# A change to a kernel

A Trainium2 kernel in raw Bass. Each change is traced through the code before it is run; then its result is given, and at the end why.

## The inputs

From the reference program:

~~~python
D_MODEL = 1024
BATCH = 1
SEQ = 256
DEPTH = 1
HEAD_DIM = 64
DILATED_GROUPS = ((128, 1), (512, 4), (2048, 16))
N_DIL = len(DILATED_GROUPS)
HEADS_PER_GROUP = 8
N_ATTN_HEADS = N_DIL * HEADS_PER_GROUP
ATTN_WIDTH = N_ATTN_HEADS * HEAD_DIM
ATTN_OUT_WIDTH = HEADS_PER_GROUP * HEAD_DIM
ATTN_BLOCK = 128
N_REL_BUCKETS = 32
REL_MAX_DISTANCE = 2048
D_INNER = 2 * D_MODEL
SSM_HEAD_DIM = 64
N_SSM_HEADS = D_INNER // SSM_HEAD_DIM
N_SSM_GROUPS = 4
HEADS_PER_SSM_GROUP = N_SSM_HEADS // N_SSM_GROUPS
D_STATE = 128
CONV_WIDTH = 4
SSD_CHUNK = 128
XBC_WIDTH = D_INNER + 2 * N_SSM_GROUPS * D_STATE
N_BRANCHES = 2
D_FF = -(-8 * D_MODEL // (3 * 256)) * 256
IN_PROJ_WIDTH = 3 * ATTN_WIDTH + D_INNER + XBC_WIDTH + N_SSM_HEADS + N_BRANCHES * D_MODEL
EPS = 1e-6
DEPTH_2 = 2
GRID_W = 64
CTX_LEN = 256
Q_BLOCK = 128
D_FF_2 = 2816
N_MOD = 9
ROPE_BASE = 10000.0
NEG = -1e30
A_HEADS = 8
A_KV_HEADS = 2
A_WINDOW = 128
B_HEADS = 4
B_V_DIM = 2 * HEAD_DIM
C_HEADS = 8
C_V = 64
def setup_inputs(seed=0):
    out = dict(first_inputs(seed))
    for name, value in second_inputs(seed + 1).items():
        if name != "x":
            out[name + "_2"] = value
    return out
def setup_inputs(seed=0):
    import zlib
    import numpy as np
    out = dict(_drawn_inputs(seed))
    spreads = {}
    factors = {'norm1_w': 3.155,
     'conv_b': 3.896,
     'ssm_norm_w': 5.359,
     'norm2_w': 4.305,
     'final_norm_w': 2.841,
     'a_q_norm_2': 8.0,
     'a_k_norm_2': 8.0,
     'a_sink_2': 8.0,
     'b_q_norm_2': 8.0,
     'b_k_norm_2': 8.0,
     'b_lambda_q1_2': 64.0,
     'b_lambda_k1_2': 64.0,
     'b_lambda_q2_2': 8.0,
     'b_lambda_k2_2': 8.0,
     'b_sub_norm_2': 6.444,
     'c_q_a_norm_2': 8.0,
     'c_kv_a_norm_2': 8.0,
     'c_w_uq_2': 3.077,
     'c_q_nope_norm_2': 8.0,
     'c_q_rope_norm_2': 8.0,
     'c_k_nope_norm_2': 8.0,
     'c_k_rope_norm_2': 8.0,
     'd_q_norm_2': 27.624,
     'd_k_norm_2': 30.631,
     'd_rpb_2': 41.036}
    for name, (base, spread) in spreads.items():
        noise = np.random.default_rng([zlib.crc32(name.encode()), seed]).standard_normal(out[name].shape)
        drawn = base * np.exp(spread * noise) if base else spread * noise
        out[name] = jnp.asarray(drawn.astype(out[name].dtype))
    for name, factor in factors.items():
        out[name] = (out[name] * factor).astype(out[name].dtype)
    return out
~~~

## The kernel

This version passes the check below. Parts that the changes do not touch are left out, as marked.

~~~python
from contextlib import ExitStack
import numpy as np
import concourse.bass as bass
from concourse import mybir
ALU = mybir.AluOpType
ACT = mybir.ActivationFunctionType
F32 = mybir.dt.float32
F32R = mybir.dt.float32r
AX = mybir.AxisListType
P = 128
S = 256
NT = S // P
D = 1024
KD = D // P
# ... lines 15 to 32 left out
FF = 2816
KF = FF // P
NMOD = 9
LAYERS = 2
CT = 8
SLOT = CT * P
RING = 6
LEAD = 3
BANKS = 3
SIDE = 4
# ... lines 43 to 50 left out
GRID_W, WIN_COLS, WIN_ROWS = 64, 16, 8
# ... lines 52 to 75 left out
def shape_constants():
# ... lines 77 to 89 left out
    first = np.clip(col - WIN_COLS // 2, 0, GRID_W - WIN_COLS)
    inside = (col[None] >= first[:, None]) & (col[None] < first[:, None] + WIN_COLS)
    parts = {
# ... lines 93 to 101 left out
    where, at = {}, 0
# ... lines 103 to 117 left out
class Steps:
    def __init__(self, engine, sem):
        self.engine, self.sem, self.done = engine, sem, 0
    def __call__(self, instruction):
        instruction.then_inc(self.sem, 1)
        self.done += 1
        self.engine.wait_ge(self.sem, self.done)
def woven(tracks):
    steps = []
    for n, (stages, a, b) in enumerate(tracks):
        mine = [(stage, i) for stage in stages for i in range(stage.n)]
        steps += [(a + (b - a) * (j + 0.5) / len(mine), n, j, *step) for j, step in enumerate(mine)]
    return [(stage, i) for _, _, _, stage, i in sorted(steps, key=lambda s: s[:3])]
def build(nc, W, consts, where, out):
    with ExitStack() as ctx:
        def sb(name, *free):
            return ctx.enter_context(nc.sbuf_tensor(name, [P, *free], F32))
        def sem(name):
            return ctx.enter_context(nc.semaphore(name))
        def raw_hi_lo(name, *free):
            start = -(-nc.sbuf_base // 32) * 32
            raw = sb(name + "_raw", *free)
            hi_at[name] = -(-nc.sbuf_base // 32) * 32
            hi = ctx.enter_context(nc.sbuf_tensor(name + "_hi", [P, *free], F32R))
            return raw, hi, nc.alloc_sbuf_tensor_at(name + "_lo", [P, *free], F32R, offset=start)
        hi_at = {}
        arena_at = -(-nc.sbuf_base // 32) * 32
        arena = ctx.enter_context(nc.sbuf_tensor("arena", [P, ARENA], F32))
        def at(start, *free):
            n = int(np.prod(free))
            assert start + n <= ARENA
            names = " ".join("abc"[:len(free)])
            return arena[:, start:start + n] if len(free) == 1 else arena[:, start:start + n].rearrange(
                f"p ({names}) -> p {names}", **dict(zip("abc", free)))
# ... lines 152 to 159 stand in the diff
        cols = sb("cols", N_COLS)
        rowv = sb("rowv", N_ROWV)
        mod = sb("mod", LAYERS * NMOD * KD, 2)
        small = sb("small", 704)
        rstd = sb("rstd", 2 * S)
        squares = sb("squares", 2, 2 * S)
        cond = sb("cond", KD, 32)
# ... lines 167 to 172 stand in the diff
        def col(name, k=0, n=1):
            a = COLS[name][0] + k
            return cols[:, a:a + n]
        def row(name):
            a, n = ROWV[name]
            return rowv[:, a:a + n]
        ident = C("ident")
        ones = C("upper")[:, P:2 * P]
        landed = [sem(f"weights_landed_{s}") for s in range(RING)]
        hi_ready, lo_ready, used = sem("weights_hi_ready"), sem("weights_lo_ready"), sem("weights_used")
        evac_act, evac_dve = sem("banks_read_by_scalar"), sem("banks_read_by_vector")
        stage_end = sem("stage_end")
        cols_in, const_in, rel_in, tokens_in, ctx_in = (
            sem(n + "_landed") for n in ("columns", "constants", "rel_table", "tokens", "context"))
        bias_in, bias_rows = sem("bias_landed"), sem("bias_rows_ready")
        squares_summed, norm_sum, norm_av, norm_vv, normed_ready = (
            sem("norm_" + n) for n in ("squares_summed", "sum_ready", "scalar_done", "vector_done", "tile_ready"))
        hid_hi, hid_ready = sem("hidden_hi_ready"), sem("hidden_lo_ready")
        merged_raw, merged_hi, merged_ready = (sem("merged_" + n) for n in ("sum_ready", "hi_ready", "lo_ready"))
        act_step, dve_step = sem("act_step"), sem("dve_step")
        mod_landed = [sem(f"mod_landed_{s}") for s in range(MOD_RING)]
        mod_used, mod_rows, mod_turned, mod_read = (
            sem("mod_" + n) for n in ("chunk_used", "rows_copied", "rows_turned", "columns_read"))
        cond_zero, cond_in = sem("cond_zeroed"), sem("cond_ready")
        mm, av, vv = sem("tensor_ready"), sem("scalar_ready"), sem("vector_ready")
        out_done = sem("output_written")
        at_scores, at_read, at_max, at_exp, at_probs, at_turned, at_copied, at_pv, at_out = (
            sem("attn_" + n) for n in ("scores_ready", "scores_read", "max_ready", "exp_ready", "probs_ready",
                                       "probs_turned", "turned_copied", "values_ready", "values_read"))
        block = ctx.enter_context(nc.Block())
# ... lines 203 to 209 stand in the diff
        scratch_rel = nc.dram_tensor("scratch_rel", (NG * HG, TOEP), F32, kind="Internal").ap()
        scratch_rpb = nc.dram_tensor("scratch_rpb", (8 * RPB_R, RPB_PAD), F32, kind="Internal").ap()
        class Stage:
            n = 1
            def sync(self, sp, i): pass
            def tensor(self, pe, i): pass
            def scalar(self, act, step, i): pass
            def vector(self, dve, step, i): pass
        chunk_at = []
        def load_chunk(sp, c):
            if c < len(chunk_at):
                weights, k, size = chunk_at[c]
                if c >= RING:
                    sp.wait_ge(used, c - RING + 1)
                sp.dma_start(w_raw[:, c % RING, 0:size], weights[k]).then_inc(landed[c % RING], 16)
        def split_hi(act, c):
            if c < len(chunk_at):
                a = slice(0, chunk_at[c][2])
                act.wait_ge(landed[c % RING], 16 * (c // RING + 1))
                se.copy(w_hi[:, c % RING, a], w_raw[:, c % RING, a]).then_inc(hi_ready, 1)
        def split_lo(dve, c):
            if c < len(chunk_at):
                a = slice(0, chunk_at[c][2])
                dve.wait_ge(hi_ready, c + 1)
                ve.tensor_tensor(w_lo[:, c % RING, a], w_raw[:, c % RING, a], w_hi[:, c % RING, a].bitcast(F32),
                                 ALU.subtract).then_inc(lo_ready, 1)
        bank_free = []
        class Stream(Stage):
# ... lines 238 to 246 left out
            def bank(self, g):
                return (self.group + g) % BANKS
            def wait_bank(self, pe, g):
                if self.group + g >= BANKS:
                    pe.wait_ge(*bank_free[self.group + g - BANKS])
# ... lines 252 to 256 left out
            def vector(self, dve, step, i):
                split_lo(dve, self.first + i + LEAD)
                self.evac_vector(dve, step, i)
            def evac_scalar(self, act, step, i): pass
            def evac_vector(self, dve, step, i): pass
            def product(self, out, c, weight_cols, weight_is_moving, x_hi, x_lo, start, stop):
                hi, lo = w_hi[:, c % RING, weight_cols], w_lo[:, c % RING, weight_cols]
                for n, (w, x) in enumerate(((hi, x_hi), (hi, x_lo), (lo, x_hi))):
                    a, b = (x, w) if weight_is_moving else (w, x)
                    last = te.matmul(out, a, b, start=start and n == 0, stop=stop and n == 2)
                return last
        class LinearF(Stream):
            def __init__(self, weights, k_tiles, blocks, x, a, dest, func=ACT.Copy, scale=None, evacs=None):
                self.place(weights)
                self.k_tiles, self.blocks, self.x, self.a = k_tiles, blocks, x, a
# ... lines 272 to 277 stand in the diff
                for q in range(CT * i, CT * (i + 1)):
                    b, k = divmod(q, self.k_tiles)
                    if k == 0:
                        self.wait_bank(pe, b)
# ... lines 282 to 287 stand in the diff
                last.then_inc(used, 1)
            def ended(self, i):
                return [b for b in range(self.blocks) if ((b + 1) * self.k_tiles - 1) // CT == i]
            def sums(self, b):
                return psum[:, self.bank(b), 0:self.w]
            def evac_scalar(self, act, step, i):
                for b in self.ended(i):
                    act.wait_ge(used, self.first + i + 1)
                    se.activation(self.dest[:, b, :], self.sums(b), self.func,
                                  scale=self.scale(b) if self.scale else 1.0).then_inc(evac_act, 1)
        class LinearT(Stream):
            def __init__(self, weights, k_tiles, width, x, tiles, dest, func=ACT.Copy):
                self.place(weights)
                self.k_tiles, self.width, self.x, self.tiles = k_tiles, width, x, tiles
                self.dest, self.func = dest, func
                self.each = self.size // width
                self.per = k_tiles // self.each
                self.groups(["evac_act"] * (len(tiles) * self.n // self.per))
            def tensor(self, pe, i):
# ... lines 307 to 320 left out
                last.then_inc(used, 1)
            def evac_scalar(self, act, step, i):
                b, part = divmod(i, self.per)
                if part == self.per - 1:
                    act.wait_ge(used, self.first + i + 1)
                    for n, t in enumerate(self.tiles):
                        g = b * len(self.tiles) + n
                        se.activation(self.dest[:, t, b * self.width:(b + 1) * self.width],
                                      psum[:, self.bank(g), 0:self.width], self.func).then_inc(evac_act, 1)
        class IntoResid(LinearF):
            def __init__(self, weights, k_tiles, x, a, gate, sums=True):
                super().__init__(weights, k_tiles, KD, x, a, None, evacs=["evac_dve"] * KD)
                self.gate, self.sums_squares = gate, sums
                self.read0 = counts["evac_dve"] - KD
                if sums:
                    self.summed = take("sums", 1) + 1
            def evac_scalar(self, act, step, i): pass
            def evac_vector(self, dve, step, i):
# ... lines 339 to 345 stand in the diff
                        at0 = self.a.start
                        for side in range(at0 // S, self.a.stop // S):
                            mine = slice(side * S, (side + 1) * S)
                            m = (layer * NMOD + which) * KD + k
                            last = ve.scalar_tensor_tensor(
                                out=resid[:, k, mine], in0=psum[:, self.bank(k), side * S - at0:(side + 1) * S - at0],
                                scalar=mod[:, m, side:side + 1], in1=resid[:, k, mine], op0=ALU.mult, op1=ALU.add)
                    last.then_inc(evac_dve, 1)
                    if self.sums_squares:
                        dve.wait_ge(evac_dve, self.read0 + k + 1)
                        total, sq = squares[:, 0, self.a], squares[:, 1, self.a]
# ... lines 357 to 366 left out
        class Norm(Stage):
            def __init__(self, a, gain, shift, into=None, squares_at=None):
                self.a, self.gain, self.shift = a, gain, shift
                self.in_place, self.squares_at = into is not None, squares_at
                self.sides = range(a.start // S, a.stop // S)
                n_sq = KD if squares_at is not None else 0
                self.sum0, self.vv0 = take("norm_sum", 1), take("norm_vv", 1 + KD)
                self.av0 = take("norm_av", n_sq + 1 + (0 if self.in_place else KD))
                self.rms0 = self.av0 + n_sq
                self.summed = counts["sums"]
                self.normed0 = None if self.in_place else take("normed", KD)
                self.have = lambda k: []
# ... lines 379 to 414 left out
            def vector(self, dve, step, i):
# ... lines 416 to 421 left out
                for k in range(KD + 1):
# ... lines 423 to 429 left out
                    if k >= 1 and not self.in_place:
                        dve.wait_ge(norm_av, self.rms0 + 1 + k)
                        hi, lo, raw = normed[0][:, k - 1], normed[1][:, k - 1], normed_raw[:, k - 1]
                        if self.shift is None:
                            last = ve.tensor_tensor(lo[:, self.a], raw[:, self.a], hi[:, self.a].bitcast(F32),
                                                    ALU.subtract)
                        else:
                            for side in self.sides:
                                a = slice(side * S, (side + 1) * S)
                                last = ve.scalar_tensor_tensor(
                                    out=lo[:, a], in0=raw[:, a], scalar=self.shift(k - 1, side),
                                    in1=hi[:, a].bitcast(F32), op0=ALU.add, op1=ALU.subtract)
                        last.then_inc(normed_ready, 1)
        def modulated(layer, shift, scale, a, squares_at=None):
            return Norm(a, lambda k, s: mod[:, (layer * NMOD + scale) * KD + k, s:s + 1],
                        lambda k, s: mod[:, (layer * NMOD + shift) * KD + k, s:s + 1], squares_at=squares_at)
        class FfnUp(LinearF):
            def __init__(self, weights, tiles, a, pair):
# ... lines 448 to 460 stand in the diff
                    else:
                        act.wait_ge(*bank_free[self.group + b])
# ... lines 463 to 473 stand in the diff
            return [t[index] for t in pair]
        TOK, CTX, ALL = slice(0, S), slice(S, 2 * S), slice(0, 2 * S)
        conv = at(0, KI, S)
        ssm_hi, ssm_lo = split_at("ssm", (4096, 0), KI, S)
        z1 = at(4096, KI, S)
        qk1 = at(8192, 24, S)
        conv_bc = at(14336, 2 * SG, S)
        v1 = at(14336, NT, AW)
        xdt = at(17408, NT, DI)
        cb = at(21504, SG, 384)
        decay = at(23040, 3, 2, 384)
# ... lines 485 to 497 left out
        merged = split_at("merged", (2048, 4096), KD, S)
# ... lines 499 to 539 left out
        class Modulation(Stage):
            def __init__(self, layer, ring, after=None):
                self.layer, self.ring, self.after = layer, ring, after
                self.n = MOD_ROUNDS * (KD + 1) + 1
                self.first = layer * MOD_ROUNDS
            def at(self, i):
                r, k = divmod(i, KD + 1)
                return self.first + r, k - 1
# ... lines 548 to 584 left out
            def scalar(self, act, step, i):
                r, k = self.at(i)
                if k == KD - 1:
# ... lines 588 to 590 left out
                    se.copy(mod_rows_sb[:, r % 2, :], psum[:, MOD_BANK, 0:MOD_W]).then_inc(mod_rows, 1)
            def vector(self, dve, step, i):
                r, k = self.at(i)
                nb = MOD_W // P
                if k < 0 and i > 0:
# ... lines 596 to 600 left out
                    ve.tensor_tensor(new, src, bias.to_broadcast([P, nb, 4, 2]), ALU.add).then_inc(mod_read, 1)
# ... lines 602 to 610 left out
        rel_mm = sem("rel_rows_ready")
        class RelRows(Stage):
# ... lines 613 to 622 left out
            def vector(self, dve, step, i):
# ... lines 624 to 626 left out
                ve.tensor_tensor(rel_rows[0:NG * HG, :], psum[0:NG * HG, SIDE, 0:TOEP],
                                 rel_tables[0:NG * HG, 1, :], ALU.add).then_inc(bias_rows, 1)
        conv_first, conv_ready = sem("conv_last_tap_ready"), sem("conv_block_ready")
        class Conv(LinearF):
            def __init__(self):
                super().__init__(W["w_x"], KD, KX, normed, TOK, None, evacs=["evac_dve"] * KX)
            def block(self, b):
                return conv_bc[:, b, :] if b < 2 * SG else conv[:, b - 2 * SG, :]
            def silu(self, act, b):
                act.wait_ge(*bank_free[self.group + b])
                y = self.block(b)
                se.activation(y, y, ACT.Silu).then_inc(conv_ready, 1)
            def evac_scalar(self, act, step, i):
                act.wait_ge(used, self.first + i + 1)
                se.activation(self.block(i), self.sums(i), ACT.Identity, bias=col("conv_b", i),
                              scale=col("conv_w", (CONV - 1) * KX + i)).then_inc(conv_first, 1)
                if i >= 2:
                    self.silu(act, i - 2)
            def evac_vector(self, dve, step, i):
                dve.wait_ge(conv_first, i + 1)
                for w in range(CONV - 1):
                    late = CONV - 1 - w
                    y = self.block(i)[:, late:S]
                    last = ve.scalar_tensor_tensor(out=y, in0=self.sums(i)[:, 0:S - late],
                                                   scalar=col("conv_w", w * KX + i), in1=y,
                                                   op0=ALU.mult, op1=ALU.add)
                    if w < CONV - 2:
                        step(last)
                last.then_inc(evac_dve, 1)
        class ConvEnd(Stage):
            def __init__(self, stage):
                self.stage = stage
# ... lines 659 to 661 left out
        dt_abs, dt_soft, dta_ready, la_sums, la_ready = (
            sem("dt_" + n) for n in ("bias_added", "softplus_ready", "decay_ready", "sums_ready", "sums_read"))
        cb_mm, cb_ready, x_turned, xdt_ready = sem("cb_ready"), sem("cb_masked"), sem("x_turned"), sem("xdt_ready")
        class DtChain(Stage):
            n = 2
            def __init__(self, stage):
                self.stage = stage
# ... lines 669 to 684 left out
            def vector(self, dve, step, i):
                if i == 0:
                    dve.wait_ge(*bank_free[self.stage.group + 1])
                    step(ve.tensor_tensor(dt_raw, dt_raw, row("dt_bias").rearrange("p (o h) -> p o h", o=1)
                                          .to_broadcast([P, NT, SH]), ALU.add))
                    raw = dt_raw.rearrange("p t h -> p (t h)")
# ... lines 691 to 742 left out
        scan_sums, scan_read, scan_exp, scan_masked, scan_y, scan_out = (
            sem("scan_" + n) for n in ("sums_ready", "sums_read", "exp_ready", "masked_ready", "y_ready", "y_read"))
        class Scan(Stage):
            n = SH // 2 + 2
            def tensor(self, pe, i):
# ... lines 748 to 759 left out
                if p >= 0:
# ... lines 761 to 763 left out
                    bank = SIDE + 2 + p % 2
# ... lines 765 to 804 left out
        gate_z, gated, gate_sq, gate_sum, gate_ms, gate_rstd, gate_raw, gate_hi, ssm_ready = (
            sem("gate_" + n) for n in ("silu_ready", "product_ready", "squares_ready", "squares_summed", "mean_ready",
                                       "rstd_ready", "normed_ready", "hi_ready", "lo_ready"))
        class Gating(Stage):
            n = 2 * SG + 1
            each = GW // P
            def __init__(self, z):
                self.z = z
# ... lines 813 to 823 left out
            def scalar(self, act, step, i):
                if i == 0:
                    act.wait_ge(*bank_free[self.z.group + self.z.blocks - 1])
                    for g in range(SG):
                        z = z1[:, self.of(g), :]
                        se.activation(z, z, ACT.Silu).then_inc(gate_z, 1)
# ... lines 830 to 834 left out
                if i == SG:
                    for half in range(2):
                        act.wait_ge(gate_ms, half + 1)
# ... lines 838 to 840 left out
                if i > SG:
                    g = i - SG - 1
                    act.wait_ge(gate_raw, g + 1)
                    se.copy(ssm_hi[:, self.of(g), :], conv[:, self.of(g), :]).then_inc(gate_hi, 1)
            def vector(self, dve, step, i):
# ... lines 846 to 851 left out
                if i == SG:
                    for half in range(2):
                        dve.wait_ge(gate_sum, 2 * half + 2)
# ... lines 855 to 857 left out
                if i > SG:
# ... lines 859 to 867 left out
                    ve.tensor_tensor(ssm_lo[:, self.of(g), :], conv[:, self.of(g), :],
                                     ssm_hi[:, self.of(g), :].bitcast(F32), ALU.subtract).then_inc(ssm_ready, 1)
# ... lines 870 to 875 left out
        rel_turned, rel_ready = sem("rel_bias_mirrored"), sem("rel_bias_ready")
# ... lines 877 to 896 left out
        class Attention1(Stage):
            n = NT * HG + 2
            def __init__(self):
                self.stat = small[:, 128:128 + 12].rearrange("p (b n) -> p b n", b=3)
# ... lines 901 to 996 left out
        class BranchGate(LinearF):
            def __init__(self, weights, dest, nth):
                super().__init__(weights, KD, KD, normed, TOK, dest)
                self.nth = nth
            def evac_scalar(self, act, step, i):
                super().evac_scalar(act, step, i)
                if i == self.n - 1:
                    act.wait_ge(*bank_free[self.group + KD - 1])
                    se.activation(self.dest, self.dest, ACT.Sigmoid).then_inc(gate_done, 1)
        class SsmBranch(LinearF):
            def __init__(self):
                super().__init__(W["w_ssm_branch"], KI, KD, (ssm_hi, ssm_lo), TOK, None, evacs=["evac_dve"] * KD)
                self.ready = lambda k: (ssm_ready, k // Gating.each + 1)
            def evac_scalar(self, act, step, i): pass
            def evac_vector(self, dve, step, i):
                for b in self.ended(i):
                    dve.wait_ge(gate_done, 1)
                    dve.wait_ge(used, self.first + i + 1)
                    ve.tensor_tensor(gate_ssm[:, b, :], self.sums(b), gate_ssm[:, b, :], ALU.mult
                                     ).then_inc(evac_dve, 1)
        class AttnBranch(LinearF):
            def __init__(self):
                super().__init__(W["w_attn_branch"], 4, KD, attn1, TOK, None, evacs=["evac_dve"] * KD)
                self.x = [t[:, 0:4, CTX] for t in normed]
                self.ready = lambda k: (a1_ready, 2)
            def evac_scalar(self, act, step, i):
                for b in self.ended(i):
                    act.wait_ge(merged_raw, b + 1)
                    se.copy(merged[0][:, b, :], merged_f32[:, b, :]).then_inc(merged_hi, 1)
            def evac_vector(self, dve, step, i):
# ... lines 1027 to 1043 left out
        class Map:
            def __init__(self, scores, biases, sink=None, minus_sink=None):
                self.scores, self.biases, self.sink, self.minus_sink = scores, biases, sink, minus_sink
                self.width = sum(n for n, _ in biases)
                self.plain = all(bias is None for _, bias in biases)
        class Unit:
            def __init__(self, maps, values, out, scale, lam=None):
                self.maps, self.values, self.out, self.scale, self.lam = maps, values, out, scale, lam
        class Attention(Stage):
            def __init__(self, units, space):
                self.units = units
                self.base = take("units", len(units))
                w = max(max(sum(m.width for m in u.maps), 128) for u in units)
                self.s = space[:, 0:3 * w].rearrange("p (b n) -> p b n", b=3)
                tiles = max(len(u.values) for u in units)
                self.turned = space[:, 3 * w:3 * w + tiles * P]
                self.stat = small[:, 128:128 + 48].rearrange("p (b n) -> p b n", b=3)
# ... lines 1061 to 1080 left out
            def scores(self, pe, u):
                for n, m in enumerate(self.units[u].maps):
                    at = 0
                    for q, keys in m.scores:
                        width = keys.shape[1]
                        bank, off = divmod((2 * (u % 2) + n) * 512 + at, 512)
# ... lines 1087 to 1110 left out
            def vector(self, dve, step, i):
                for u in range(len(self.units) + 2):
# ... lines 1113 to 1136 left out
                    if u >= 2:
# ... lines 1138 to 1141 left out
                        else:
                            hi, lo = unit.out
# ... lines 1144 to 1146 left out
            def plain_maximum(self, dve, u):
                unit, stat, k = self.units[u], self.stat[:, u % 3, :], len(self.units[u].maps)
                bank, width, sink = 2 * (u % 2), unit.maps[0].width, unit.maps[0].sink
# ... lines 1150 to 1186 left out
        class Only(Stage):
            def __init__(self, engine, program):
                setter = {"tensor": 0, "scalar": 1, "vector": 2}[engine]
                self.which, self.program = setter, program
# ... lines 1191 to 1199 left out
        class Mirror(Stage):
            def __init__(self, flat, mirror, loads, mask=None):
                self.flat, self.mirror, self.loads, self.mask = flat, mirror, loads, mask
                self.banks = flat.shape[1] // 512
                self.mm0, self.vv0 = take("mm", self.banks), take("vv", self.banks)
                self.landed = take("bias", 16 * len(loads)) + 16 * len(loads)
# ... lines 1206 to 1222 left out
        class Turn(Stage):
            def __init__(self, tiles, evac, lo=None):
                self.tiles, self.evac, self.lo, self.each = tiles, evac, lo, 4
                self.banks = -(-len(tiles) // self.each)
                self.mm0, self.av0 = take("mm", self.banks), take("av", self.banks)
# ... lines 1228 to 1244 left out
        class HeadNorm(Stage):
            def __init__(self, items, space):
                self.items = items
                self.av0, self.vv0 = take("av", len(items) + 1), take("vv", 1)
                self.squares, self.stats, at, st = [], [], 0, 576
                for _, tiles, heads, width, *_ in items:
                    self.squares.append(space[:, at:at + tiles * heads * width])
                    self.stats.append(small[:, st:st + tiles * heads])
                    at, st = at + tiles * heads * width, st + tiles * heads
                assert st <= 700 and at <= space.shape[1]
                self.all_stats = small[:, 576:st]
# ... lines 1256 to 1318 left out
        hn_sq, hn_ms, hn_rstd, hn_done = (
            sem("heads_" + n) for n in ("squares_ready", "mean_ready", "rstd_ready", "normed"))
        class HeadItem:
            def __init__(self, x, heads, width, needs, to=None, gain=None, turn=None):
                self.x, self.heads, self.width, self.needs = x, heads, width, needs
                self.to, self.gain, self.turn = to if to is not None else x, gain, turn
        class HeadNorms(Stage):
            def __init__(self, items, space):
                self.items, self.n = items, len(items) + 2
                self.base = take("heads", len(items))
                self.space = space
                self.stat = small[:, 576:576 + 24].rearrange("p (b n) -> p b n", b=3)
# ... lines 1331 to 1336 left out
            def scalar(self, act, step, i):
# ... lines 1338 to 1343 left out
                if 1 <= i <= len(self.items):
                    _, stat = self.slot(i - 1)
# ... lines 1346 to 1357 left out
            def apply(self, dve, step, j):
# ... lines 1359 to 1380 left out
                ve.tensor_tensor(it.to, it.x, rot, ALU.add).then_inc(hn_done, 1)
        tables_ready = sem("rotation_tables_ready")
        class GainTables(Stage):
            def __init__(self, gains, cos, sin, width, tables):
                self.gains, self.cos, self.sin, self.width, self.tables = gains, cos, sin, width, tables
# ... lines 1386 to 1397 left out
        tn_mm, tn_hi, tn_done = sem("turned_ready"), sem("turned_hi_copied"), sem("turned_copied")
        class TurnItem:
            def __init__(self, tiles, needs, out, scale=1.0, pair=False):
                self.tiles, self.needs, self.out, self.scale, self.pair = tiles, needs, out, scale, pair
        class Turns(Stage):
            def __init__(self, items):
                self.items, self.n = items, len(items)
                self.base = take("turns", len(items))
                self.hi0 = take("turned_hi", sum(it.pair for it in items))
# ... lines 1407 to 1420 left out
            def scalar(self, act, step, i):
# ... lines 1422 to 1427 left out
                se.activation(out, src, ACT.Copy, scale=it.scale).then_inc(tn_hi if it.pair else tn_done, 1)
            def vector(self, dve, step, i):
                it = self.items[i]
                if it.pair:
                    dve.wait_ge(tn_hi, self.hi0 + sum(a.pair for a in self.items[:i]) + 1)
                    hi, lo = it.out
# ... lines 1434 to 1436 left out
                    ve.scalar_tensor_tensor(out=lo, in0=src, scalar=it.scale, in1=hi.bitcast(F32),
                                            op0=ALU.mult, op1=ALU.subtract).then_inc(tn_done, 1)
        aa_scores, aa_max, aa_exp, aa_probs, aa_turned, aa_copied, aa_copied2, aa_pv, aa_out = (
            sem("pair_" + n) for n in ("scores_ready", "max_ready", "exp_ready", "probs_ready", "probs_turned",
                                       "turned_copied", "second_turned_copied", "values_ready", "values_read"))
        class Pair:
            def __init__(self, maps, bias, values, out, needs=(), minus_sink=None, lam=None):
                self.maps, self.bias, self.values, self.out = maps, bias, values, out
                self.needs, self.minus_sink, self.lam = needs, minus_sink, lam
                self.width = maps[0][1].shape[1]
        class Attend(Stage):
            def __init__(self, units, s, turned):
# ... lines 1449 to 1453 left out
                joint, single = take("joint", 0), take("single", 0)
# ... lines 1455 to 1463 left out
            def tensor(self, pe, i):
# ... lines 1465 to 1473 left out
                if 2 <= i < len(self.units) + 2:
                    j, u = i - 2, self.units[i - 2]
                    pe.wait_ge(*u.probs)
                    if j >= 1:
                        pe.wait_ge(aa_copied, self.base + j)
                        pe.wait_ge(*self.units[j - 1].second)
# ... lines 1480 to 1484 left out
                if i >= 3:
                    j, u = i - 3, self.units[i - 3]
                    pe.wait_ge(aa_copied, self.base + j + 1)
                    pe.wait_ge(*u.second)
# ... lines 1489 to 1497 left out
            def scalar(self, act, step, i):
# ... lines 1499 to 1508 left out
                if 2 <= i < len(self.units) + 2:
# ... lines 1510 to 1514 left out
                    se.copy(self.turned[:, j % 2, 0, 0:w], psum[:, 4, 0:w]).then_inc(aa_copied, 1)
# ... lines 1516 to 1540 left out
            def maxima(self, dve, i):
# ... lines 1542 to 1552 left out
                for n in range(2):
                    first = 3e38 if u.minus_sink is None else u.minus_sink[:, n:n + 1]
# ... lines 1555 to 1557 left out
            def weights(self, dve, step, i):
# ... lines 1559 to 1584 left out
        lam_dots, lam_ready = sem("lambda_dots_ready"), sem("lambda_exp_ready")
        class Lambda(Stage):
# ... lines 1587 to 1590 left out
            def vector(self, dve, step, i):
# ... lines 1592 to 1595 left out
                ve.tensor_reduce(lam_tmp, lam_prod, AX.X, ALU.add).then_inc(lam_dots, 1)
# ... lines 1597 to 1620 left out
        sub_squares, sub_ms, sub_rstd, sub_done = (
            sem("sub_" + n) for n in ("squares_ready", "mean_ready", "rstd_ready", "normed"))
        class SubNorm(Stage):
            n = 2
            def __init__(self, t, after):
                self.t, self.after = t, after
                self.base = take("sub", 1)
                self.y = ab[:, t, BQ:BQ + 512]
                self.r, self.fits, self.total = (small[:, 600 + 12 * self.base + 4 * k:604 + 12 * self.base + 4 * k]
                                                 for k in range(3))
# ... lines 1631 to 1715 left out
        def mla_units():
            units = []
            for t in range(NT):
                for h in range(8):
                    m = Map([(mq_t[0:MQ, h, t * P:(t + 1) * P], mk_t[0:MQ, h, :])], [(2 * S, None)])
                    units.append(Unit([m], [kv[:, kt, h * P + HD:(h + 1) * P] for kt in range(TT)],
                                      both(normed, slice((h % 2) * HD, (h % 2 + 1) * HD), h // 2,
                                           slice(t * P, (t + 1) * P)), MQ ** -0.5))
            return units
        result = at(0, NT, D)
        class GridLoad(Stage):
            def __init__(self, loads, after):
                self.loads, self.after = loads, after
            def sync(self, sp, i):
                sp.wait_ge(*self.after)
                for dst, src in self.loads:
                    sp.dma_start(dst, src).then_inc(bias_in, 16)
        class Store(Stage):
            def sync(self, sp, i):
                sp.wait_ge(stage_end, 3 * sum(meet for _, meet in segments))
# ... lines 1736 to 1744 stand in the diff
        norm1 = Norm(TOK, lambda k, s: col("norm1", k), None, squares_at=norm1_sq)
        norm1.have = lambda k: [(tokens_in, 16), (cols_in, 16), (const_in, 32)]
        dt_proj = LinearT(W["w_dt"], KD, SH, normed, (0, 1), dt_raw)
        dt_proj.ready = norm1.ready
        conv_x = Conv()
        z_proj = LinearF(W["w_z"], KD, KI, normed, TOK, z1)
        qk_proj = LinearF(W["w_qk"], KD, 24, normed, TOK, qk1, scale=lambda b: HD ** -0.5 if b < 12 else 1.0)
        v_proj = LinearT(W["w_v"], KD, WT, normed, (0, 1), v1)
        mod_ring0 = [t[:, k:k + 4, CTX] for t in (resid, normed_raw, under_hi) for k in (0, 4)]
        mod_ring1 = [at(17408 + MOD_CHUNK * s, 4, MOD_W) for s in range(MOD_RING)]
        segments.append(([
            ([Setup(), norm1, FirstChunks(), dt_proj, conv_x, ConvEnd(conv_x), z_proj, qk_proj, v_proj], 0, 1),
# ... lines 1757 to 1776 left out
        class Merged(Stage):
            def __init__(self, steps):
                self.steps, self.n = steps, len(steps)
# ... lines 1780 to 1793 left out
        first = [norm, *ffn(W["w_gu10"], W["w_down10"], KF, ALL, hidden, (0, 2), norm)]
# ... lines 1795 to 1815 left out
        def turn_two(start, m, tiles, need, dest, scale=1.0):
# ... lines 1817 to 1820 left out
        for tiles, first_head in ((ctx_t, 0), (x_t, 4)):
# ... lines 1822 to 1824 left out
        for tiles, first_head in ((x_t, 8), (ctx_t, 12)):
# ... lines 1826 to 1864 left out
        for layer, shift, n, gate in ((0, 6, 20, 8), (1, 0, 11, 2)):
# ... lines 1866 to 1917 left out
        def _(sp):
# ... lines 1919 to 1922 left out
        def _(pe):
# ... lines 1924 to 1928 left out
        def _(act):
# ... lines 1930 to 1935 left out
        def _(dve):
# ... lines 1937 to 2008 left out
def kernel(**inputs):
# ... lines 2010 to 2016 left out
    W = {name: nc.dram_tensor("in_" + name, a.shape, F32, kind="ExternalInput").ap() for name, a in laid.items()}
# ... lines 2018 to 2021 left out
~~~

## The check

Each version is built for the chip and then run in the instruction-level simulator with its race detector on. The run must end, and the outputs must be finite and agree with the reference within bounds. A version can fail by a data race, a semaphore race, a deadlock, NaN or inf, wrong values, a read of memory that it has not written, or a refusal by the build. The simulator fills memory that was never written with NaN and refuses most reads of bytes that still belong to an earlier tile.

## Change 1, to the kernel above

~~~diff
--- before.py
+++ after.py
@@ -152,8 +152,11 @@
         def split_at(name, starts, *free):
             return [nc.alloc_sbuf_tensor_at(name + part, [P, *free], F32R, offset=arena_at + 4 * start)
                     for part, start in zip(("_hi", "_lo"), starts)]
+        def parts_at(name, start, *free):
+            return nc.alloc_sbuf_tensor_at(name, [P, 2, *free], F32R, offset=start)
         w_raw, w_hi, w_lo = raw_hi_lo("weights", RING, SLOT)
         normed_raw, *normed = raw_hi_lo("normed", KD, 2 * S)
+        normed_parts = parts_at("normed_parts", hi_at["normed"] - 4 * KD * 2 * S, KD, 2 * S)
         under_hi = nc.alloc_sbuf_tensor_at("under_normed_hi", [P, KD, 2 * S], F32, offset=hi_at["normed"])
         resid = sb("resid", KD, 2 * S)
         const = sb("const", where["onehot"][0])
@@ -167,6 +170,8 @@
         psum = ctx.enter_context(nc.psum_tensor("psum", [P, 8, 512], F32))
         hidden = [at(KF * 512, KF, 512), *split_at("hidden", (0, KF * 512), KF, 512)]
         hidden_x = [at(KF * S, KF, S), *split_at("hidden_x", (0, KF * S), KF, S)]
+        hidden_up = at(0, KF, S)
+        hidden_parts = parts_at("hidden_parts", arena_at, KF, S)
         def C(name):
             a, n = where[name]
             return const[:, a:a + n]
@@ -203,7 +208,7 @@
         te, ve, se, ge = nc.tensor, nc.vector, nc.scalar, nc.gpsimd
         counts = {"mm": 0, "av": 0, "vv": 0, "units": 0, "bias": 48, "normed": 0, "sums": 0, "norm_sum": 0,
                   "norm_av": 0, "norm_vv": 0, "hidden": 0, "heads": 0, "turns": 0, "turned_hi": 0, "pairs": 0, "joint": 0,
-                  "single": 0, "sub": 0, "evac_act": 0, "evac_dve": 0, "merged": 0}
+                  "single": 0, "sub": 0, "evac_act": 0, "evac_dve": 0, "merged": 0, "silu": 0}
         def take(name, n):
             counts[name] += n
             return counts[name] - n
@@ -272,6 +277,7 @@
                 self.w = a.stop - a.start
                 self.dest, self.func, self.scale = dest, func, scale
                 self.groups(evacs or ["evac_act"] * blocks)
+            parts = None
             def tensor(self, pe, i):
                 c = self.first + i
                 pe.wait_ge(lo_ready, c + 1)
@@ -282,6 +288,13 @@
                     if b == 0 and self.ready:
                         pe.wait_ge(*self.ready(k))
                     j = q % CT
+                    if self.parts is not None:
+                        a, bank = slice(j * P, (j + 1) * P), self.bank(b)
+                        te.matmul(psum[:, bank, :].rearrange("p (n t) -> p n t", n=2), w_hi[:, c % RING, a],
+                                  self.parts[:, :, k, self.a], start=k == 0, stop=False)
+                        last = te.matmul(psum[:, bank, 0:S], w_lo[:, c % RING, a], self.x[0][:, k, self.a],
+                                         start=False, stop=k == self.k_tiles - 1)
+                        continue
                     last = self.product(psum[:, self.bank(b), 0:self.w], c, slice(j * P, (j + 1) * P), False,
                                         self.x[0][:, k, self.a], self.x[1][:, k, self.a],
                                         k == 0, k == self.k_tiles - 1)
@@ -339,7 +352,15 @@
                 for k in self.ended(i):
                     dve.wait_ge(used, self.first + i + 1)
                     r = resid[:, k, self.a]
-                    if self.gate is None:
+                    if self.parts is not None:
+                        gate = 1.0 if self.gate is None else mod[:, (self.gate[0] * NMOD + self.gate[1]) * KD + k, 0:1]
+                        for half in range(2):
+                            last = ve.scalar_tensor_tensor(
+                                out=r, in0=psum[:, self.bank(k), half * S:(half + 1) * S], scalar=gate, in1=r,
+                                op0=ALU.mult, op1=ALU.add)
+                            if half == 0:
+                                step(last)
+                    elif self.gate is None:
                         last = ve.tensor_tensor(r, r, self.sums(k), ALU.add)
                     else:
                         layer, which = self.gate
@@ -448,13 +469,13 @@
                 super().__init__(weights, KD, 2 * tiles, normed, a, None, evacs=["evac_act", "evac_dve"] * tiles)
                 self.pair = pair
                 self.hid0 = take("hidden", tiles)
-            def parts(self, h):
+            def tiles_of(self, h):
                 return [t[:, h, :] for t in self.pair]
             def hidden_ready(self, k):
                 return hid_ready, self.hid0 + k + 1
             def evac_scalar(self, act, step, i):
                 for b in self.ended(i):
-                    raw, hi, _ = self.parts(b // 2)
+                    raw, hi, _ = self.tiles_of(b // 2)
                     if b % 2 == 0:
                         act.wait_ge(used, self.first + i + 1)
                         se.activation(raw, self.sums(b), ACT.Silu).then_inc(evac_act, 1)
@@ -463,11 +484,45 @@
                         se.copy(hi, raw).then_inc(hid_hi, 1)
             def evac_vector(self, dve, step, i):
                 for b in self.ended(i):
-                    raw, hi, lo = self.parts(b // 2)
+                    raw, hi, lo = self.tiles_of(b // 2)
                     if b % 2 == 1:
                         dve.wait_ge(*bank_free[self.group + b - 1])
                         dve.wait_ge(used, self.first + i + 1)
                         ve.tensor_tensor(raw, raw, self.sums(b), ALU.mult).then_inc(evac_dve, 1)
+                        dve.wait_ge(hid_hi, self.hid0 + b // 2 + 1)
+                        ve.tensor_tensor(lo, raw, hi.bitcast(F32), ALU.subtract).then_inc(hid_ready, 1)
+        hid_half, hid_silu, hid_gate = (
+            sem("hidden_" + n) for n in ("first_half_copied", "silu_ready", "product_ready"))
+        class FfnUpHalves(FfnUp):
+            def __init__(self, weights, tiles, a, pair):
+                LinearF.__init__(self, weights, KD, 2 * tiles, normed, a, None, evacs=["evac_dve"] * (2 * tiles))
+                self.pair, self.parts = pair, normed_parts
+                self.hid0, self.silu0 = take("hidden", tiles), take("silu", tiles)
+            def halves(self, b):
+                return [psum[:, self.bank(b), half * S:(half + 1) * S] for half in range(2)]
+            def evac_scalar(self, act, step, i):
+                for b in self.ended(i):
+                    raw, hi, _ = self.tiles_of(b // 2)
+                    act.wait_ge(used, self.first + i + 1)
+                    se.copy(raw if b % 2 == 0 else hidden_up[:, b // 2, :], self.halves(b)[0]).then_inc(hid_half, 1)
+                    if b % 2 == 0:
+                        act.wait_ge(*bank_free[self.group + b])
+                        se.activation(raw, raw, ACT.Silu).then_inc(hid_silu, 1)
+                    else:
+                        act.wait_ge(hid_gate, self.silu0 + b // 2 + 1)
+                        se.copy(hi, raw).then_inc(hid_hi, 1)
+            def evac_vector(self, dve, step, i):
+                for b in self.ended(i):
+                    raw, hi, lo = self.tiles_of(b // 2)
+                    dve.wait_ge(hid_half, 2 * self.silu0 + b + 1)
+                    if b % 2 == 0:
+                        ve.tensor_tensor(raw, raw, self.halves(b)[1], ALU.add).then_inc(evac_dve, 1)
+                    else:
+                        up = hidden_up[:, b // 2, :]
+                        ve.tensor_tensor(up, up, self.halves(b)[1], ALU.add).then_inc(evac_dve, 1)
+                        dve.wait_ge(*bank_free[self.group + b])
+                        dve.wait_ge(hid_silu, self.silu0 + b // 2 + 1)
+                        ve.tensor_tensor(raw, raw, up, ALU.mult).then_inc(hid_gate, 1)
                         dve.wait_ge(hid_hi, self.hid0 + b // 2 + 1)
                         ve.tensor_tensor(lo, raw, hi.bitcast(F32), ALU.subtract).then_inc(hid_ready, 1)
         def both(pair, *index):
@@ -1736,9 +1791,11 @@
                 sp.dma_start(out[0].rearrange("(t p) n -> p t n", p=P), result).then_inc(out_done, 16)
                 sp.wait_ge(out_done, 16)
         def ffn(up, down, tiles, a, pair, gate, norm):
-            first = FfnUp(up, tiles, a, pair)
+            first = (FfnUpHalves if pair is hidden_x else FfnUp)(up, tiles, a, pair)
             first.ready = norm.ready
             second = IntoResid(down, tiles, pair[1:], slice(0, a.stop - a.start), gate)
+            if pair is hidden_x:
+                second.parts = hidden_parts
             second.ready = first.hidden_ready
             return [first, second]
         segments = []
~~~

### Trace

1. Hunks in order.
 - `parts_at`, `normed_parts`: F32R alias [P,2,8,512] over the normed lo and hi bytes.
 - `hidden_up`: F32 view of arena floats 0..5631. `hidden_parts`: F32R alias [P,2,22,256] at the arena start.
 - `counts` gains "silu".
 - `LinearF`: `parts = None`, and a two-matmul branch in `tensor` that fills a whole bank.
 - `IntoResid.evac_vector`: two adds into `resid`, with `step` between them.
 - `FfnUp.parts` becomes `tiles_of`. New semaphores are `hid_half`, `hid_silu`, `hid_gate`, and new class `FfnUpHalves` has every bank on `evac_dve`.
 - `ffn` chooses the new path when `pair is hidden_x`.

2. Does `normed_parts` cover exactly the two parts? `raw_hi_lo` puts lo at `start`, where raw sits. Raw takes 8*512*4 = 16384 bytes, a multiple of 32, so `hi_at` = start + 16384. The alias starts at `hi_at - 16384` = start. Index 0 is lo and index 1 is hi, each 16384 bytes. The extent ends where hi ends, so no new space is used.

3. `hidden_parts` starts at `arena_at`. `hidden_x` hi is at float 0 and lo at 22*256 = 5632; the alias's second index steps 5632 floats. Index 0 is hi and index 1 is lo, opposite to the normed case. Does the reversal matter? The w_lo product uses `self.x[0]`, which is `normed[0]` = hi for the up product and `pair[1:][0]` = hi for the down product. The halves are later summed, so their order is irrelevant. The three products hi*hi, hi*lo and lo*hi are all present once.

4. PSUM flags. For k=0 the first matmul has `start=True` over 512 columns (2 x 256), which is one bank of 2048 bytes. The second has `start=False` on columns 0:256, whose bits were just set, and adds. At k=1 up to the last k both matmuls add. Only the second ever has `stop=True`, and never over columns 256:512. The Trainium skill's PSUM page says the last flag has no observable effect and behaves as 0x0, so the right half holds its full sum. Nothing opens another group in that bank: `wait_bank` holds the next user.

5. Operand legality. The moving operand is partition plus [2,256], 512 elements; the output is contiguous [2,256] in one bank. Both operands are F32R. The bytes were written under `normed` or `hidden_x` hi/lo, all F32R tensors. For the up product `first.ready = norm.ready` is awaited for every k at b=0. For the down product `hidden_ready(k)` is awaited, incremented after lo, which itself follows `hid_hi`. Both indices of the alias are therefore written before reading.

6. `continue` skips `product`, but `last` was set to the second matmul, and `last.then_inc(used, 1)` follows the loop. All earlier matmuls of the chunk precede it in PE program order, and matmuls complete in that order per the skill's TensorE page. `used` keeps its count.

7. `FfnUpHalves`, chunks: k_tiles = 8 and CT = 8, so `ended(i)` = [i]. With silu0 = 0:
 - b=0. ACT waits `used`, copies columns 0:256 to raw[0], hid_half=1. DVE waits hid_half 1, adds columns 256:512, `evac_dve` +1. ACT waits that value, runs Silu in place, hid_silu=1.
 - b=1. ACT copies to up[0], hid_half=2. DVE waits 2, adds, `evac_dve` +1, waits for that itself and for hid_silu 1, multiplies into raw, hid_gate=1. ACT waits hid_gate 1, copies raw to hi, hid_hi. DVE waits `hid_hi` and writes lo.
 - b=20, tile 10: DVE waits hid_half 21. b=21: waits 22 and hid_silu 11.
 - b=43, tile 21: hid_half 44, hid_silu 22, hid_gate 22.
 For a second such stage silu0 would be `tiles` and `2 * self.silu0` the copies already made. Each semaphore has a single incrementing engine and its counts are in order.

8. Is a bank released before ACT has read it? `evac_dve` comes from a DVE add that waited on hid_half, incremented by ACT's copy on completion. So release covers both readers. ACT and DVE never touch that bank together, and the collision rule of bank times quadrant is met; PE is meanwhile writing one of the other two banks.

9. Aliasing: `hidden_up[h]` occupies the bytes of hi[h]. The hi copy waits on `hid_gate`, whose multiply read `up`; only then is up overwritten. `raw` and lo share bytes as before: the subtract reads raw and writes lo in place at identical addresses. Another tile's bytes are at another h.

10. Is the earlier write to arena floats 0.. a WAR with a former stage? The first hi write used to follow an `evac_dve` wait in step 1. The first up write now stands in step 1 too, after the b=0 `evac_dve` wait of step 0 and `used`. These cover earlier DVE and PE work. What tracks run beside this stage is in left-out lines; the hi tile was already written there in the same step.

11. Deadlock through waits in both directions: ACT in an even step now waits for DVE. DVE first needs `split_lo`, hence ACT's `split_hi` of that step. The order in `Stream.scalar` is left out, but odd steps already had ACT waiting on that step's DVE evacuation with the same need. The even case has the same shape.

12. `IntoResid`: 22 chunks; block 0 ends in chunk 2, block 1 in chunk 5, block 7 in chunk 21. Half 0 writes r and `step` waits for its completion, so half 1 reads the new r. Half 1 carries `evac_dve`, once per k, matching `read0 + k + 1`. A gated index is (layer*9+which)*8+k at side 0, right for a slice 0:256. An immediate 1.0 serves the ungated case. One input is PSUM and one SBUF, within the one-PSUM-input rule.

13. Name clash: the method `parts` would have been non-None in `LinearF.tensor`; it is renamed and the visible callers are changed. Full-width `FfnUp` keeps `parts = None`, its semaphores and its alternating evacs. The `hid_hi` counts remain one per tile in both classes.

14. Weighing: no fault follows from the printed lines. The riskiest access is ACT's write of `hidden_up` over hi's bytes, closed by `act.wait_ge(hid_gate, self.silu0 + b // 2 + 1)` before the hi copy. Next is the never-stopped right half, closed on the chip by the flag's lack of effect. The remaining risk is in the hidden track layout and in builder checks. The forecast is a pass.

Verdict before the run: it passes the check (chance of passing: 88 in 100).

### Result

The version read memory that it had not written, or went out of bounds.

~~~text
RuntimeError: Attempt to read data for sbuf tensor normed_parts_51 (id: 13) accessed memory that's potentially conflicting with
  - normed_hi (line 141, 
~~~

## Trying a fix

The message, cut after "line 141,", refuses a read through `normed_parts_51` (id 13) of bytes belonging to `normed_hi`; line 141 is that tensor's allocation in `raw_hi_lo`. `Norm` writes hi and lo through `normed`, the separately allocated tensors. The new `te.matmul` in `LinearF.tensor` reads `self.parts[:, :, k, self.a]`, a tensor nobody wrote. Trace step 5 found the bytes written, but ownership goes to the writing tensor. The line `normed_parts = parts_at(...)` set it off; `hidden_parts` repeats the slip over `hidden_x`. A repair must make writer and reader one tensor. Index 1 is hi for `normed_parts`, index 0 for `hidden_parts`. Redefining the two lists at their allocation redirects every printed writer and reader, whereas editing each write would touch many lines.

~~~diff
--- before.py
+++ after.py
@@ -158,4 +158,5 @@
         normed_raw, *normed = raw_hi_lo("normed", KD, 2 * S)
         normed_parts = parts_at("normed_parts", hi_at["normed"] - 4 * KD * 2 * S, KD, 2 * S)
+        normed = [normed_parts[:, 1, :, :], normed_parts[:, 0, :, :]]
         under_hi = nc.alloc_sbuf_tensor_at("under_normed_hi", [P, KD, 2 * S], F32, offset=hi_at["normed"])
         resid = sb("resid", KD, 2 * S)
@@ -170,7 +171,7 @@
         psum = ctx.enter_context(nc.psum_tensor("psum", [P, 8, 512], F32))
         hidden = [at(KF * 512, KF, 512), *split_at("hidden", (0, KF * 512), KF, 512)]
-        hidden_x = [at(KF * S, KF, S), *split_at("hidden_x", (0, KF * S), KF, S)]
         hidden_up = at(0, KF, S)
         hidden_parts = parts_at("hidden_parts", arena_at, KF, S)
+        hidden_x = [at(KF * S, KF, S), hidden_parts[:, 0, :, :], hidden_parts[:, 1, :, :]]
         def C(name):
             a, n = where[name]
~~~

Every hi and lo write through `normed` and `hidden_x` now enters the tensor that the wide matmul reads, at unchanged addresses and with no added space. The lists hold access patterns instead of handles; printed uses only index, slice and bitcast them, but a left-out use might need a handle. The right bank half never receives `stop=True`, and the simulator may object where the chip does not. Both risks look smaller than the chance of a pass. Chance of passing: 80 in 100.

The patched version passed the check.

The run confirms that shared tensors satisfy the check, and that no left-out use needed a handle and the unstopped half is accepted. It was not run on a chip. Addresses and order are unchanged, so the patch quiets the check and gives up nothing. `hidden_x` was never tested alone. The cause's "`Norm` writes hi and lo through `normed`" is printed for lo only; the hi write is in left-out lines.

## Why change 1 failed

The rule comes from the check's description and the message: the simulator refuses most reads through one tensor of bytes that still belong to another, even when the addresses match and the write is complete. Before the change, each part was read through the tensor that had written it: `product` took `self.x[0]` and `self.x[1]`.

On a chip the code gives the same F32R bytes, complete before the read because of `norm.ready`. The operand's later dims step inside one partition's row, as the Trainium skill's SBUF page requires.

The trace in hindsight. Step 5 went wrong. It noted that the bytes "were written under `normed` or `hidden_x` hi/lo" and closed with "Both indices of the alias are therefore written before reading". It assumed that equal address, dtype and order in time were enough for the check. The printed `alloc_sbuf_tensor_at(name, [P, 2, *free], F32R, offset=start)` showed a separate tensor, and no line of the diff writes through it. Steps 2 and 3 placed the two aliases correctly, but did not ask through which tensor the bytes are written.

Step 14 was also wrong to say that "no fault follows from the printed lines", since the separate allocation and the read through it are both printed. It ranked `hidden_up` as the riskiest access. Its bytes are written and read through `arena` before `hi` overwrites them. Steps 4 and 9, on the flags and on the reuse of those bytes, hold, and the patched version passed with both left as they were.

To carry over. When a change reads bytes through a second tensor laid over them, check that the last writes to those bytes go through that same tensor, not only that addresses and waits agree.
